# A change to a kernel

A Trainium2 kernel in raw Bass. Each change is traced through the code before it is run; then its result is given, and at the end why.

## The inputs

From the reference program:

~~~python
D_MODEL = 1024
BATCH = 1
SEQ = 512
DEPTH = 1
HEAD_DIM = 64
DSA_HEADS = 8
DSA_Q_RANK = 256
DSA_KV_RANK = 128
IDX_HEADS = 4
IDX_DIM = 64
DSA_TOPK_MAX = 256
MOBA_HEADS = 8
MOBA_BLOCK = 256
MOBA_TOPK = 3
D_FF = 2816
N_MOD = 9
DSA_Q_CHUNK = 128
MOBA_Q_CHUNK = 16
EPS = 1e-6
DSA_WIDTH = DSA_HEADS * HEAD_DIM
MOBA_WIDTH = MOBA_HEADS * HEAD_DIM
IN_SPLITS = (DSA_Q_RANK, DSA_KV_RANK, IDX_DIM, IDX_HEADS, MOBA_WIDTH, MOBA_WIDTH, MOBA_WIDTH, D_MODEL, D_MODEL)
IN_WIDTH = DSA_Q_RANK + DSA_KV_RANK + IDX_DIM + IDX_HEADS + 3 * MOBA_WIDTH + 2 * D_MODEL
kernel_name = "hybrid_dsa_moba_macaron_adaln"
_drawn_inputs = setup_inputs
def setup_inputs(seed: int = 0) -> dict:
    key = jax.random.key(seed)
    ks = jax.random.split(key, 32)
    def nrm(k, shape, scale):
        return jax.random.normal(k, shape, jnp.float32) * scale
    def gain(k, shape):
        return 1.0 + 0.02 * jax.random.normal(k, shape, jnp.float32)
    L = DEPTH
    return {
        "x": nrm(ks[0], (BATCH, SEQ, D_MODEL), 1.0),
        "c": nrm(ks[1], (BATCH, D_MODEL), 1.0),
        "w_ada": nrm(ks[2], (L, D_MODEL, N_MOD * D_MODEL), 0.1 * D_MODEL ** -0.5),
        "b_ada": nrm(ks[3], (L, N_MOD * D_MODEL), 0.01),
        "g_ffn1": gain(ks[4], (L, D_MODEL)),
        "w1_ffn1": nrm(ks[5], (L, D_MODEL, D_FF), D_MODEL ** -0.5),
        "w3_ffn1": nrm(ks[6], (L, D_MODEL, D_FF), D_MODEL ** -0.5),
        "w2_ffn1": nrm(ks[7], (L, D_FF, D_MODEL), D_FF ** -0.5),
        "g_mix": gain(ks[8], (L, D_MODEL)),
        "w_in": nrm(ks[9], (L, D_MODEL, IN_WIDTH), D_MODEL ** -0.5),
        "g_cq": gain(ks[10], (L, DSA_Q_RANK)),
        "g_ckv": gain(ks[11], (L, DSA_KV_RANK)),
        "g_kidx": gain(ks[12], (L, IDX_DIM)),
        "b_kidx": nrm(ks[13], (L, IDX_DIM), 0.01),
        "w_uq": nrm(ks[14], (L, DSA_Q_RANK, DSA_HEADS, HEAD_DIM), DSA_Q_RANK ** -0.5),
        "w_qidx": nrm(ks[15], (L, DSA_Q_RANK, IDX_HEADS, IDX_DIM), DSA_Q_RANK ** -0.5),
        "w_uk": nrm(ks[16], (L, DSA_KV_RANK, DSA_HEADS, HEAD_DIM), DSA_KV_RANK ** -0.5),
        "w_uv": nrm(ks[17], (L, DSA_KV_RANK, DSA_HEADS, HEAD_DIM), DSA_KV_RANK ** -0.5),
        "w_proj_dsa": nrm(ks[18], (L, DSA_WIDTH, D_MODEL), DSA_WIDTH ** -0.5),
        "w_proj_moba": nrm(ks[19], (L, MOBA_WIDTH, D_MODEL), MOBA_WIDTH ** -0.5),
        "w_out": nrm(ks[20], (L, D_MODEL, D_MODEL), D_MODEL ** -0.5),
        "g_ffn2": gain(ks[21], (L, D_MODEL)),
        "w1_ffn2": nrm(ks[22], (L, D_MODEL, D_FF), D_MODEL ** -0.5),
        "w3_ffn2": nrm(ks[23], (L, D_MODEL, D_FF), D_MODEL ** -0.5),
        "w2_ffn2": nrm(ks[24], (L, D_FF, D_MODEL), D_FF ** -0.5),
        "g_final": gain(ks[25], (D_MODEL,)),
    }
def setup_inputs(seed=0):
    import zlib
    import numpy as np
    out = dict(_drawn_inputs(seed))
    spreads = {}
    factors = {'g_ffn1': 2.668, 'g_ckv': 8.0, 'b_kidx': 2.989, 'g_ffn2': 7.078, 'g_final': 2.799}
    for name, (base, spread) in spreads.items():
        noise = np.random.default_rng([zlib.crc32(name.encode()), seed]).standard_normal(out[name].shape)
        drawn = base * np.exp(spread * noise) if base else spread * noise
        out[name] = __import__('jax').numpy.asarray(drawn.astype(out[name].dtype))
    for name, factor in factors.items():
        out[name] = (out[name] * factor).astype(out[name].dtype)
    return out
~~~

## The kernel

This version passes the check below. Parts that the changes do not touch are left out, as marked.

~~~python
from contextlib import ExitStack
import concourse.bass as bass
from concourse import mybir
F32 = mybir.dt.float32
F32R = mybir.dt.float32r
ALU = mybir.AluOpType
ACT = mybir.ActivationFunctionType
AX = mybir.AxisListType
P = 128
SEQ = 512
D_MODEL = 1024
D_FF = 2816
HEADS = 8
HEAD_DIM = 64
IDX_HEADS = 4
TOPK = 128
EPS = 1e-6
KD = D_MODEL // P
KF = D_FF // P
KH = KF // 2
QT = SEQ // P
HP = HEADS // 2
N_MOD = 9
RAW = 4
SPL = 2
U_UP = [0, 108]
U_DOWN = [44, 152]
U_LAT = 60
U_QKV = 64
U_GATE = 76
U_MERGE = 92
U_OUT = 100
QKV_COL = 452
R_BADA, R_G1, R_GM, R_G2, R_GF, R_CQ, R_CKV, R_C, R_GK, R_BK = 0, 72, 80, 88, 96, 104, 106, 107, 115, 116
N_ROWS = 117
ADA_FIRST = 2 * KD
ADA_GROUPS = 4
N_ADA = N_MOD * KD - ADA_FIRST
MASKED = -1.0e30
FUTURE = -3.0e38
TAKEN = -3.3e38
def build_layer(nc, x_in, c_in, w_ada, b_ada, g_ffn1, w1_ffn1, w3_ffn1, w2_ffn1, g_mix, w_in, g_cq, g_ckv,
                g_kidx, b_kidx, w_uq, w_qidx, w_uk, w_uv, w_proj_dsa, w_proj_moba, w_out, g_ffn2, w1_ffn2,
                w3_ffn2, w2_ffn2, g_final, out):
    ctx = ExitStack()
    with ctx:
        base = -(-nc.sbuf_base // 64) * 64
        def at(name, shape, offset, dt=F32):
            return nc.alloc_sbuf_tensor_at(name, [P] + shape, dt, offset=base + offset)
        raw = [at(f"raw{r}", [KH * P], r * 5632) for r in range(RAW)]
        w_hi = [at(f"w_hi{r}", [KH * P], 22528 + r * 5632, F32R) for r in range(SPL)]
        w_lo = [at(f"w_lo{r}", [KH * P], 33792 + r * 5632, F32R) for r in range(SPL)]
        xT = at("xT", [KD, SEQ], 45056)
        h_hi = at("h_hi", [KD, SEQ], 61440, F32R)
        h_lo = at("h_lo", [KD, SEQ], 77824, F32R)
        big = 94208
        g_hi = at("g_hi", [KF, SEQ], big, F32R)
        g_lo = at("g_lo", [KF, SEQ], big + 45056, F32R)
        tmp = at("tmp", [4, SEQ], big + 90112)
        nrm = at("nrm", [4, SEQ], big + 81920)
        ada = at("ada", [4, KD, P], big + 98304)
        ada0 = at("ada0", [ADA_GROUPS, KD, 4 * P], big)
        x_tok = at("x_tok", [QT, D_MODEL], big + 98304)
        x_sq = at("x_sq", [QT, D_MODEL], 77824)
        mod_row = at("mod_row", [2, SEQ], big + 65536)
        dq = at("dq", [HP, SEQ], big)
        dk = at("dk", [HP, SEQ], big + 8192)
        dv = at("dv", [QT, SEQ], big + 16384)
        qi = at("qi", [2, SEQ], big + 24576)
        ki = at("ki", [SEQ], big + 28672)
        score = at("score", [3, SEQ], big + 30720)
        dist = at("dist", [SEQ], big + 36864)
        mq = at("mq", [HP, SEQ], big + 38912)
        mk = at("mk", [HP, SEQ], big + 47104)
        mv = at("mv", [QT, SEQ], big + 55296)
# ... lines 76 to 81 left out
        max8 = at("max8", [3, 8], big + 73728)
        gate = [at(f"gate{g}", [SEQ], big + (75776 + 2048 * g if g < KD else 38912 + 2048 * (g - KD))) for g in range(2 * KD)]
        o_hi = [at(f"o_hi{p}", [SEQ], big + (92160 + 2048 * p if p < HP else 55296 + 2048 * (p - HP)), F32R)
                for p in range(2 * HP)]
        o_lo = [at(f"o_lo{p}", [SEQ], big + (100352 + 2048 * p if p < HP else (24576, 26624, 28672, 108544)[p - HP]), F32R)
                for p in range(2 * HP)]
        cq = at("cq", [2, SEQ], big + 75776)
# ... lines 89 to 105 left out
        mods = at("mods", [N_MOD * KD], msc + 2560)
        c_act = at("c_act", [KD], msc + 2880)
        a_mul = at("a_mul", [3, KD], msc + 2944)
        o_mul = at("o_mul", [3, KD], msc + 3072)
        stats = at("stats", [QT, 6], msc + 3200)
        mean = at("mean", [QT, 2], msc + 3328)
        k_rstd = at("k_rstd", [QT, 2], msc + 3392)
        widx = at("widx", [QT, IDX_HEADS], msc + 3456)
        nmax = at("nmax", [4, 1], msc + 3520)
        psumq = at("psumq", [4, 1], msc + 3552)
        rsum = at("rsum", [4, 1], msc + 3584)
        eps = at("eps", [1], msc + 3616)
        warm = at("warm", [1], msc + 3648)
        rtok = at("rtok", [QT], msc + 3680)
        tsum = at("tsum", [QT], msc + 3744)
        lat_rt = at("lat_rt", [2, QT], msc + 3712)
        ps = ctx.enter_context(nc.psum_tensor("ps", [P, 8, SEQ], F32))
        B_SUM, B_MOD = 4, 5
        def sem(name):
            return ctx.enter_context(nc.semaphore(name))
        x_in_sem = [sem(f"x_in{t}") for t in range(QT)]
        x_even = sem("x_even")
        s_rows = sem("s_rows")
        raw_in = [sem(f"raw_in{r}") for r in range(RAW)]
        hi_done = sem("hi_done")
        lo_done = sem("lo_done")
        unit_done = sem("unit_done")
        silu_done = sem("silu_done")
        g_done = sem("g_done")
        ghi_done = sem("ghi_done")
        glo_done = sem("glo_done")
        x_done = sem("x_done")
        tok_sum = sem("tok_sum")
        sq_done = sem("sq_done")
        acc_done = sem("acc_done")
        sum_done = sem("sum_done")
        sqrt_done = sem("sqrt_done")
        diag_done = sem("diag_done")
        row_done = sem("row_done")
        rstd_done = sem("rstd_done")
        u_done = sem("u_done")
        hhi_done = sem("hhi_done")
        hlo_done = sem("hlo_done")
        ada0_in = [[sem(f"ada0_in{r}_{half}") for half in range(2)] for r in range(ADA_GROUPS)]
        ada_in = [sem(f"ada_in{r}") for r in range(4)]
        ada_step = sem("ada_step")
        ada_sum = sem("ada_sum")
        ada_used = sem("ada_used")
        row_psum = sem("row_psum")
# ... lines 155 to 198 left out
        mg_y = sem("mg_y")
        yhi_done = sem("yhi_done")
        ylo_done = sem("ylo_done")
        fin_done = sem("fin_done")
        fin_psum = sem("fin_psum")
        fin_tok = sem("fin_tok")
        fin_act = sem("fin_act")
        fin_dve = sem("fin_dve")
        s_out = sem("s_out")
        def ktiles(w):
            return w.rearrange("(k p) n -> p k n", p=P)
        w_up = [[ktiles(w1_ffn1[0]), ktiles(w3_ffn1[0])], [ktiles(w1_ffn2[0]), ktiles(w3_ffn2[0])]]
        w_dn = [ktiles(w2_ffn1[0]), ktiles(w2_ffn2[0])]
        w_in_v, w_out_v = ktiles(w_in[0]), ktiles(w_out[0])
        w_pd_v, w_pm_v = ktiles(w_proj_dsa[0]), ktiles(w_proj_moba[0])
        w_ada_v = ktiles(w_ada[0])
        def nk_of(u):
            return KH if U_DOWN[0] <= u < U_LAT or u >= U_DOWN[1] else KD
        N_UNITS = U_DOWN[1] + 2 * KD
        def done(u):
            return u + 1 + SPL
        def split(u):
            return u + 1 + RAW
        def load_unit(sp, u, j, first, second, nk):
            sp.wait_ge(lo_done, u + 1)
            dst = raw[j][:, 0:nk * P].rearrange("p (k n) -> p k n", k=nk)
            m = first.shape[1]
            sp.dma_start(dst[:, 0:m], first).then_inc(raw_in[j], 16)
            sp.dma_start(dst[:, m:nk], second).then_inc(raw_in[j], 16)
        def load_cols(sp, u, j, w, col, k0, nk):
            m = nk // 2
            load_unit(sp, u, j, w[:, k0:k0 + m, bass.ds(col, P)], w[:, k0 + m:k0 + nk, bass.ds(col, P)], nk)
        def arrivals(u4):
            return 32 * (u4 + 1)
        def split_hi(act, u4, j, nk):
            act.wait_ge(raw_in[j], arrivals(u4))
            act.wait_ge(unit_done, 4 * u4 + j + 1)
            nc.scalar.activation(w_hi[j % SPL][:, 0:nk * P], raw[j][:, 0:nk * P], ACT.Copy).then_inc(hi_done, 1)
        def split_lo(dve, u4, j, nk):
            dve.wait_ge(hi_done, 4 * u4 + j + 1)
            nc.vector.tensor_tensor(w_lo[j % SPL][:, 0:nk * P], raw[j][:, 0:nk * P],
                                    w_hi[j % SPL][:, 0:nk * P].bitcast(F32), ALU.subtract).then_inc(lo_done, 1)
        def hi_u(act, u):
            if u < N_UNITS:
                split_hi(act, u // 4, u % 4, nk_of(u))
        def lo_u(dve, u):
            if u < N_UNITS:
                split_lo(dve, u // 4, u % 4, nk_of(u))
        def mm3(bank, j, kk, rhs_hi, rhs_lo, start, stop):
            hi = w_hi[j % SPL][:, kk * P:(kk + 1) * P]
            lo = w_lo[j % SPL][:, kk * P:(kk + 1) * P]
            nc.tensor.matmul(ps[:, bank, :], hi, rhs_hi, start=start, stop=False)
            nc.tensor.matmul(ps[:, bank, :], hi, rhs_lo, start=False, stop=False)
            return nc.tensor.matmul(ps[:, bank, :], lo, rhs_hi, start=False, stop=stop)
        def unit(bank, j, rhs_hi, rhs_lo, nk=KD, k0=0, start=True, stop=True):
            for kk in range(nk):
                last = mm3(bank, j, kk, rhs_hi[:, k0 + kk, :], rhs_lo[:, k0 + kk, :],
                           start and kk == 0, stop and kk == nk - 1)
            return last
        def act_square(act, n, k):
            act.wait_ge(x_done, KD * n + k + 1)
            if k >= 2:
                act.wait_ge(acc_done, 6 * (n - 1) + k - 1)
            nc.scalar.activation(tmp[:, k % 2, :], xT[:, k, :], ACT.Square).then_inc(sq_done, 1)
        def dve_square_sum(dve, n, k):
            if not 1 <= k < KD - 1:
                return
            dve.wait_ge(sq_done, KD * (n - 1) + k + 1)
            if k > 1:
                dve.wait_ge(acc_done, 6 * (n - 1) + k - 1)
            nc.vector.tensor_tensor(tmp[:, 2, :], tmp[:, 2 if k > 1 else 0, :], tmp[:, k % 2, :], ALU.add)\
                .then_inc(acc_done, 1)
        def pe_keep_busy(count):
            for _ in range(count):
                nc.tensor.matmul(ps[:, 7, 0:P], ident[:, :], ones[:, :], start=True, stop=True)
        def pe_token_sums(pe, n):
            pe.wait_ge(acc_done, 6 * n)
            pe.wait_ge(sq_done, KD * n)
            for t in range(QT):
                nc.tensor.matmul(ps[:, B_SUM, t:t + 1], tmp[:, 2, t * P:(t + 1) * P], ones[:, 0:1], start=True, stop=False)
                last = nc.tensor.matmul(ps[:, B_SUM, t:t + 1], tmp[:, (KD - 1) % 2, t * P:(t + 1) * P], ones[:, 0:1],
                                        start=False, stop=True)
            last.then_inc(sum_done, 1)
        def pe_sum(pe, n):
            if n:
                pe_keep_busy(8)
                pe_token_sums(pe, n)
                pe_keep_busy(6)
            pe.wait_ge(diag_done, n + 1)
            nc.tensor.matmul(ps[:, B_SUM, :], ones[:, :], tmp[:, 3, :], start=True, stop=True).then_inc(row_done, 1)
            if n:
                pe_keep_busy(10)
        def act_warm(act, func):
            act.wait_ge(const_done, 2)
            nc.scalar.activation(warm[:, :], eps[:, :], func)
        def act_sqrt(act, n):
            if n:
                act.wait_ge(sum_done, n)
            else:
                act.wait_ge(tok_sum, QT)
            nc.scalar.activation(rtok[:, :], ps[:, B_SUM, 0:QT] if n else tsum[:, :], ACT.Sqrt, bias=eps[:, :], scale=1.0 / D_MODEL)\
                .then_inc(sqrt_done, 1)
        def dve_diag(dve, dst, r, done_sem, count):
            nc.vector.reciprocal(r, r).then_inc(rstd_done, 1)
            dve.wait_ge(rstd_done, count)
            nc.vector.tensor_tensor(dst.rearrange("p (t n) -> p t n", t=QT), ident[:, :].unsqueeze(1).broadcast_to([P, QT, P]),
                                    r.unsqueeze(2).broadcast_to([P, QT, P]), ALU.mult).then_inc(done_sem, 1)
        def dve_rstd(dve, n):
            dve.wait_ge(sqrt_done, n + 1)
            dve_diag(dve, tmp[:, 3, :], rtok[:, :], diag_done, n + 1 + (2 if n > 1 else 0))
            dve.wait_ge(row_done, n + 1)
        def dve_scaled(n, k):
            nc.vector.scalar_tensor_tensor(nrm[:, k % 4, :], ps[:, B_SUM, :], a_mul[:, n, k:k + 1], xT[:, k, :],
                                           ALU.mult, ALU.mult).then_inc(u_done, 1)
        def dve_low(dve, n, k):
            dve.wait_ge(hhi_done, KD * n + k + 1)
            nc.vector.scalar_tensor_tensor(h_lo[:, k, :], nrm[:, k % 4, :], mods[:, 24 * n + k:24 * n + k + 1],
                                           h_hi[:, k, :].bitcast(F32), ALU.add, ALU.subtract).then_inc(hlo_done, 1)
        def dve_h(dve, n):
            dve_rstd(dve, n)
            dve_scaled(n, 0)
            for k in range(1, KD):
                dve_scaled(n, k)
                dve_low(dve, n, k - 1)
            dve_low(dve, n, KD - 1)
        def act_h(act, n):
            act_sqrt(act, n)
            for k in range(KD):
                act.wait_ge(u_done, KD * n + k + 1)
                nc.scalar.activation(h_hi[:, k, :], nrm[:, k % 4, :], ACT.Identity,
                                     bias=mods[:, 24 * n + k:24 * n + k + 1]).then_inc(hhi_done, 1)
            if n == 2:
                act_warm(act, ACT.Silu)
        def load_rows(eng, vectors):
            for r, src in vectors:
                v = src[0].rearrange("(r n) -> r n", n=P)
                eng.dma_start(rows[r:r + v.shape[0], :], v).then_inc(s_rows, 16)
        def sp_ffn(sp, f, first):
            with sp.Fori(first, KF // 2) as i:
                for j in range(4):
                    load_cols(sp, U_UP[f] + 4 * i + j, j, w_up[f][j % 2], i * (2 * P) + (j // 2) * P, 0, KD)
            with sp.Fori(0, KD // 2) as i:
                for j in range(4):
                    load_cols(sp, U_DOWN[f] + 4 * i + j, j, w_dn[f], i * (2 * P) + (j // 2) * P, (j % 2) * KH, KH)
        def pe_ada(pe, n, slot):
            pe.wait_ge(ada_sum, n + 1)
            nc.tensor.matmul(ps[:, B_MOD, bass.ds(n + ADA_FIRST, 1)], ada_acc[:, slot, :], ones[:, 0:1],
                             start=True, stop=True).then_inc(ada_used, 1)
        def pe_first_pair(pe, u, ready, at_, bank=0):
            lag = 5
            pe.wait_ge(lo_done, split(u))
            for kk in range(KD + lag):
                for q, k in ((0, kk), (1, kk - lag)):
                    if q == 0 and k < KD:
                        pe.wait_ge(ready, at_ + k + 1)
                    if q == 1 and k == 0:
                        pe.wait_ge(lo_done, split(u + 1))
                    if 0 <= k < KD:
                        last = mm3(bank + q, u + q, k, h_hi[:, k, :], h_lo[:, k, :], k == 0, k == KD - 1)
                        if k == KD - 1:
                            last.then_inc(unit_done, 1)
        def pe_ffn(pe, f):
            def up(i, j):
                pe.wait_ge(lo_done, U_UP[f] + 4 * i + j + 1 + RAW)
                if j % 2 == 0:
                    pe.wait_ge(g_done, KF * f + 2 * i + j // 2 + 1)
                unit(j, j, h_hi, h_lo).then_inc(unit_done, 1)
            pe_first_pair(pe, U_UP[f], hlo_done, KD * 2 * f)
            for j in range(4):
                if j >= 2:
                    up(0, j)
                if f == 0 and j:
                    pe_ada(pe, j - 1, (j - 1) % 2)
            with pe.Fori(1, KF // 2) as i:
# ... lines 373 to 378 left out
            def down(i, with_ada, tiles):
                for j in range(4):
                    pe.wait_ge(lo_done, U_DOWN[f] + 4 * i + j + 1 + RAW)
                    if j % 2 == 0:
                        pe.wait_ge(g_done, KF * (f + 1) + 1)
                        pe.wait_ge(x_done, KD * (1 + 2 * f) + 2 * i + j // 2 - 1)
                    pe.wait_ge(glo_done, KF * f + KH * (j % 2 + 1))
                    unit(j // 2, j, g_hi, g_lo, nk=KH, k0=KH * (j % 2), start=j % 2 == 0, stop=j % 2 == 1)\
                        .then_inc(unit_done, 1)
                    if with_ada:
                        pe.wait_ge(mod_done, 1)
                        pe_ada(pe, 2 * KF + 4 * i + j, j % 2)
                    if j in tiles:
                        pe_token_major(pe, 2 * i + j // 2 - 1, (j // 2 + 1) % 2)
            if f == 0:
                with pe.Fori(0, KD // 2 - 1) as i:
                    down(i, True, ())
                down(KD // 2 - 1, False, ())
            else:
                down(0, False, (2,))
                with pe.Fori(1, KD // 2) as i:
                    down(i, False, (0, 2))
                pe_token_major(pe, KD - 1, (KD - 1) % 2)
        def pe_token_major(pe, d, slot):
            pe.wait_ge(fin_done, d + 1)
            pe.wait_ge(g_done, 2 * KF + 2)
            for t in range(QT):
                last = nc.tensor.transpose(ps[:, 2 + slot, t * P:(t + 1) * P], fin[:, slot, t * P:(t + 1) * P], ident[:, :])
            last.then_inc(fin_psum, 1)
        def act_pair(act, f, i, jp, nk):
            u = U_UP[f] + 4 * i + 2 * jp
            pair = KF * f + 2 * i + jp
            act.wait_ge(unit_done, u + 1 + SPL)
            act.wait_ge(g_done, pair + 1)
            nc.scalar.activation(tmp[:, jp, :], ps[:, 2 * jp, :], ACT.Silu).then_inc(silu_done, 1)
            split_hi(act, U_UP[f] // 4 + i + (jp == 1), (2 * jp + 2) % 4, nk)
            split_hi(act, U_UP[f] // 4 + i + (jp == 1), (2 * jp + 3) % 4, nk)
            act.wait_ge(g_done, pair + 1 + 2)
            nc.scalar.activation(g_hi[:, bass.ds(2 * i + jp, 1), :], tmp[:, 2 + jp:3 + jp, :],
                                 ACT.Copy).then_inc(ghi_done, 1)
            if f == 0:
                for j in (2 * jp, 2 * jp + 1):
                    act_ada(act, 4 * i + j + 4, j)
        def act_ada(act, n, slot):
            if not isinstance(n, int) or n >= 4:
                act.wait_ge(ada_sum, n - 3)
            act.dma_start(ada[:, slot], w_ada_v[:, :, bass.ds(n * P + ADA_FIRST * P, P)]).then_inc(ada_in[slot], 16)
        def dve_pair(dve, f, i, jp, nk):
            pair = KF * f + 2 * i + jp
            for q in (2, 3):
                split_lo(dve, U_UP[f] // 4 + i + (jp == 1), (2 * jp + q) % 4, nk)
            dve.wait_ge(silu_done, pair + 1)
            dve.wait_ge(unit_done, U_UP[f] + 4 * i + 2 * jp + 2 + SPL)
            nc.vector.tensor_tensor(tmp[:, 2 + jp, :], tmp[:, jp, :], ps[:, 2 * jp + 1, :],
                                    ALU.mult).then_inc(g_done, 1)
            dve.wait_ge(ghi_done, pair + 1)
            nc.vector.tensor_tensor(g_lo[:, bass.ds(2 * i + jp, 1), :], tmp[:, 2 + jp:3 + jp, :],
                                    g_hi[:, bass.ds(2 * i + jp, 1), :].bitcast(F32), ALU.subtract).then_inc(glo_done, 1)
        def pairs(eng, f, step):
            with eng.Fori(0, KF // 2 - 1) as i:
                step(eng, f, i, 0, KD)
                step(eng, f, i, 1, KD)
            step(eng, f, KF // 2 - 1, 0, KD)
            step(eng, f, KF // 2 - 1, 1, KH)
        def act_down(act, f):
            for d in range(KD):
                hi_u(act, U_DOWN[f] + 2 * d + 2)
                if f == 0 and d < 4:
                    act_ada(act, 2 * KF + 4 + 2 * d, (2 * d) % 4)
                    act_ada(act, 2 * KF + 5 + 2 * d, (2 * d + 1) % 4)
                if d == KD - 1:
                    act_warm(act, ACT.Sqrt)
                act_square(act, 1 + 2 * f, d)
                if f:
                    act_final(act, d)
                hi_u(act, U_DOWN[f] + 2 * d + 3)
        def act_final(act, d):
            if d >= 2:
                act.wait_ge(fin_psum, d - 1)
            nc.scalar.activation(fin[:, d % 2, :], xT[:, d, :], ACT.Copy, scale=cols[:, R_GF + d:R_GF + d + 1])\
                .then_inc(fin_done, 1)
            if d:
                act_token_major(act, d - 1)
        def act_token_major(act, d):
            act.wait_ge(fin_psum, d + 1)
            nc.scalar.activation(out_tok[:, :, d * P:(d + 1) * P], ps[:, 2 + d % 2, :].rearrange("p (t n) -> p t n", t=QT),
                                 ACT.Copy).then_inc(fin_tok, 1)
        def residual(dve, n, d, bank):
            nc.vector.scalar_tensor_tensor(xT[:, d, :], ps[:, bank, :], o_mul[:, n, d:d + 1], xT[:, d, :],
                                           ALU.mult, ALU.add).then_inc(x_done, 1)
        def dve_down(dve, f):
            if f == 0:
                dve_gate(dve)
            for d in range(KD):
                lo_u(dve, U_DOWN[f] + 2 * d + 2)
                dve_square_sum(dve, 1 + 2 * f, d - 1)
                dve.wait_ge(unit_done, done(U_DOWN[f] + 2 * d + 1))
                residual(dve, 2 * f, d, d % 2)
                lo_u(dve, U_DOWN[f] + 2 * d + 3)
        def dve_gate(dve):
            dve.wait_ge(ada_used, 2 + 2 * KF)
            nc.vector.tensor_tensor(mods[:, 16:24], ps[:, B_MOD, 16:24], cols[:, 16:24], ALU.add).then_inc(mod_done, 1)
            dve.wait_ge(mod_done, 1)
            nc.vector.tensor_scalar(o_mul[:, 0, :], mods[:, 16:24], 0.5, 0.5, ALU.mult, ALU.add).then_inc(mod_done, 1)
            dve.wait_ge(mod_done, 2)
        def dve_mods(dve):
            dve.wait_ge(ada_used, 2 + N_MOD * KD - ADA_FIRST)
            nc.vector.tensor_tensor(mods[:, 24:72], ps[:, B_MOD, 24:72], cols[:, 24:72], ALU.add).then_inc(mod_done, 1)
            dve.wait_ge(mod_done, 3)
            nc.vector.tensor_scalar(o_mul[:, 1, :], mods[:, 40:48], 1.0, None, ALU.add).then_inc(mod_done, 1)
            nc.vector.tensor_scalar(o_mul[:, 2, :], mods[:, 64:72], 0.5, 0.5, ALU.mult, ALU.add).then_inc(mod_done, 1)
            for n, r in ((1, R_GM), (2, R_G2)):
                nc.vector.scalar_tensor_tensor(a_mul[:, n, :], mods[:, 24 * n + 8:24 * n + 16], 1.0, cols[:, r:r + KD],
                                               ALU.add, ALU.mult).then_inc(mod_done, 1)
            dve.wait_ge(mod_done, 7)
        steps = [(b, hp, e, c) for b in range(2) for hp in range(HP) for e in range(2) for c in range(QT)]
        NST = len(steps)
        B_S, B_T, B_O = (0, 1), (2, 3), (6, 7)
        OUT_BANK = (2, 3, 0, 1)
        GATE_TILES = 2 * KD * KD
        gate_tiles, given = [], 0
        for n in range(NST + 5):
            take = min(3 if n < 18 else 2 if n < 46 else 1, GATE_TILES - given)
            gate_tiles.append(range(given, given + take))
            given += take
        assert given == GATE_TILES
        def gates_ended(n):
            return [i // KD for i in gate_tiles[n] if i % KD == KD - 1] if 0 <= n < NST + 5 else []
        def mod0_col(r):
            return (KD if r % 2 == 0 else 0) + 4 * (r // 2)
        def mod0_before(r):
            return 3 * (r // 2) + 2 * (r % 2)
        block = ctx.enter_context(nc.Block())
        @block.sync
        def _(sp):
            load_rows(sp, ((R_C, c_in), (R_BADA, b_ada), (R_G1, g_ffn1), (R_GM, g_mix), (R_G2, g_ffn2)))
            for t in range(QT):
                sp.dma_start(x_tok[:, t, :], x_in[0, t * P:(t + 1) * P, :]).then_inc(x_in_sem[t], 16)
            def ada_group(r):
                c = (r // 2) * 4 * P + (D_MODEL if r % 2 == 0 else 0)
                for half in range(2):
                    k = half * KD // 2
                    sp.dma_start(ada0[:, r, k:k + KD // 2, :], w_ada_v[:, k:k + KD // 2, c:c + 4 * P])\
                        .then_inc(ada0_in[r][half], 16)
            ada_group(0)
            ada_group(1)
            for j in range(2):
                load_cols(sp, j, j, w_up[0][j], 0, 0, KD)
            ada_group(2)
            ada_group(3)
            for j in range(2):
                load_cols(sp, 2 + j, 2 + j, w_up[0][j], P, 0, KD)
            sp_ffn(sp, 0, 1)
            for q in range(4):
                load_cols(sp, U_LAT + q, q, w_in_v, q * P, 0, KD)
            for q in range(4):
                load_cols(sp, U_QKV + q, q, w_in_v, QKV_COL + q * P, 0, KD)
            sp.wait_ge(unit_done, done(U_LAT - 1))
            sp.dma_start(s_uq[:], w_uq[0].rearrange("(k p) h d -> p k (h d)", p=P)).then_inc(small_in, 16)
            sp.dma_start(s_qidx[:], w_qidx[0].rearrange("(k p) h d -> p k (h d)", p=P)).then_inc(small_in, 16)
            sp.dma_start(s_uk[:], w_uk[0].rearrange("p h d -> p (h d)")).then_inc(small_in, 16)
            sp.dma_start(s_uv[:], w_uv[0].rearrange("p h d -> p (h d)")).then_inc(small_in, 16)
            with sp.Fori(0, 6) as i:
                for j in range(4):
                    load_cols(sp, U_QKV + 4 + 4 * i + j, j, w_in_v, i * (4 * P) + (QKV_COL + (4 + j) * P), 0, KD)
            for q in range(KD):
                load_unit(sp, U_MERGE + q, q % 4, w_pd_v[:, :, q * P:(q + 1) * P], w_pm_v[:, :, q * P:(q + 1) * P], KD)
            for q in range(KD):
                load_cols(sp, U_OUT + q, q % 4, w_out_v, q * P, 0, KD)
            sp_ffn(sp, 1, 0)
            for t in range(QT):
                sp.wait_ge(fin_act if t % 2 == 0 else fin_dve, t // 2 + 1)
                sp.dma_start(out[0, t * P:(t + 1) * P, :], out_tok[:, t, :]).then_inc(s_out, 16)
            sp.wait_ge(s_out, 16 * QT)
        @block.tensor
        def _(pe):
            pe.sem_inc(unit_done, SPL)
            pe.sem_inc(ada_used, 2)
            pe.wait_ge(s_rows, 16 * 12)
# ... lines 558 to 568 left out
            def group_row(r):
                pe.wait_ge(ada0_in[r][1], 16)
                for k in range(KD // 2, KD):
                    nc.tensor.matmul(ps[0:1, 6 + r % 2, :], c_act[:, k:k + 1], ada0[:, r, k, :], start=k == KD // 2, stop=False)
            def group_columns(r):
                pe.wait_ge(dve_ada, KD // 2 * (r + 1))
                nc.tensor.matmul(ps[0:1, 6 + r % 2, :], ones[:, 0:1], ada0[:, r, KD // 2 - 1, :], start=False, stop=True)\
                    .then_inc(row_psum, 1)
                pe.wait_ge(row_copied, r + 1)
                if r:
                    pe.wait_ge(mod0_done, mod0_before(r - 1) + 1)
                for q in range(4):
                    n = mod0_col(r) + q
                    last = nc.tensor.matmul(ps[:, B_MOD, n:n + 1], mod_row[0:1, r % 2, q * P:(q + 1) * P], ones[0:1, 0:1],
                                            start=True, stop=True)
                last.then_inc(ada0_sum, 1)
# ... lines 585 to 597 left out
            def single(u):
                pe.wait_ge(lo_done, split(u))
                if u >= U_LAT + 4:
                    pe.wait_ge(evac, u - U_LAT - 3)
                for kk in range(KD):
                    last = mm3(u % 4, u, kk, h_hi[:, kk, :], h_lo[:, kk, :], kk == 0, kk == KD - 1)
                last.then_inc(unit_done, 1)
            pe_first_pair(pe, U_LAT, hlo_done, KD)
            single(U_LAT + 2)
            single(U_LAT + 3)
            single(U_QKV)
            single(U_QKV + 1)
# ... lines 610 to 633 left out
            for n in range(14):
# ... lines 635 to 637 left out
                if n < 6:
                    for r in range(2):
                        w = s_qidx[:, r, n * P:(n + 1) * P] if n < 2 else s_uq[:, r, (n - 2) * P:(n - 1) * P]
                        last = nc.tensor.matmul(ps[:, bank, :], w, cq[:, r, :], start=r == 0, stop=r == 1)
                elif n < 10:
                    last = nc.tensor.matmul(ps[:, bank, :], s_uk[:, (n - 6) * P:(n - 5) * P], ckv[:, :], start=True, stop=True)
                else:
                    last = nc.tensor.matmul(ps[:, bank, :], ckv[:, (n - 10) * P:(n - 9) * P], s_uv[:, :], start=True, stop=True)
                last.then_inc(prj_psum, 1)
# ... lines 647 to 660 left out
            def value_tile(t):
                if t == 0:
                    pe.wait_ge(evac, 16)
                if t >= 2:
                    pe.wait_ge(vt_done, t - 1)
                for hp in range(HP):
                    last = nc.tensor.transpose(ps[:, B_O[t % 2], hp * P:(hp + 1) * P], mvT[:, hp, t * P:(t + 1) * P], ident[:, :])
                last.then_inc(vt_psum, 1)
            def gate_tile(i):
                g, kk = i // KD, i % KD
                if kk == 0:
                    pe.wait_ge(lo_done, split(U_GATE + g))
                    if g < 2:
                        pe.wait_ge(is_relu, 3 * IDX_HEADS)
                    else:
                        pe.wait_ge(evac, 16 + g - 1)
                last = mm3(4 + g % 2, g, kk, h_hi[:, kk, :], h_lo[:, kk, :], kk == 0, kk == KD - 1)
                if kk == KD - 1:
                    last.then_inc(unit_done, 1)
            def scores(n):
                b, hp, e, c = steps[n]
                q, k = ((mq, mk), (dq, dk))[b]
                if n >= 2:
                    pe.wait_ge(s_used, n - 1)
                o = 64 * e
                nc.tensor.matmul(ps[:, B_S[n % 2], 0:(c + 1) * P], q[o:o + 64, hp, c * P:(c + 1) * P],
                                 k[o:o + 64, hp, 0:(c + 1) * P], start=True, stop=True).then_inc(s_psum, 1)
            def transposes(n):
                c = steps[n][3]
                pe.wait_ge(p_done, n + 1)
                if n >= 2:
                    pe.wait_ge(pt_done, n - 1)
                for s in range(c + 1):
                    last = nc.tensor.transpose(ps[:, B_T[n % 2], s * P:(s + 1) * P], prob[n % 4][:, s * P:(s + 1) * P], ident[:, :])
                last.then_inc(pt_psum, 1)
            def values(n):
# ... lines 697 to 700 left out
                if n == 0:
                    pe.wait_ge(vt_done, QT)
                if pair >= 2 and e == 0 and c == 0:
                    pe.wait_ge(olo_done, pair - 1)
                for s in range(c + 1):
# ... lines 706 to 722 left out
            for q in range(KD):
                pe.wait_ge(lo_done, split(U_MERGE + q))
                if q < 2:
                    pe.wait_ge(evac, 31 + q)
                else:
                    pe.wait_ge(mg_free, 2 * (q - 1))
                for half in (1, 0):
                    for kk in range(HP):
                        tile = (1 - half) * HP + kk
                        pe.wait_ge(olo_done, 2 * HP if half == 0 else HP)
                        last = mm3(4 * half + q % 2, q, half * HP + kk, o_hi[tile][:, :], o_lo[tile][:, :], kk == 0, kk == HP - 1)
                last.then_inc(unit_done, 1)
            pe_first_pair(pe, U_OUT, ylo_done, 0, OUT_BANK[0])
            for q in range(2, KD):
                pe.wait_ge(lo_done, split(U_OUT + q))
                if q < 4:
                    pe.wait_ge(mg_free, 2 * KD)
                else:
                    pe.wait_ge(x_done, 2 * KD + q - 3)
                unit(OUT_BANK[q % 4], q, h_hi, h_lo).then_inc(unit_done, 1)
# ... lines 743 to 746 left out
        def _(act):
# ... lines 748 to 759 left out
            for k in range(0, KD, 2):
                act.wait_ge(xt_psum, k + 1)
                nc.scalar.activation(xT[:, k, :], ps[:, k % 4, :], ACT.Copy).then_inc(x_even, 1)
            def row_copy(r):
                act.wait_ge(row_psum, r + 1)
                nc.scalar.activation(mod_row[0:1, r % 2, :], ps[0:1, 6 + r % 2, :], ACT.Copy).then_inc(row_copied, 1)
            row_copy(0)
            row_copy(1)
            for k in range(KD):
                act.wait_ge(u_done, k + 1)
                act.wait_ge(mod0_done, mod0_before(2 if k < 4 else 4))
                nc.scalar.activation(h_hi[:, k, :], nrm[:, k % 4, :], ACT.Identity, bias=mods[:, k:k + 1]).then_inc(hhi_done, 1)
                if k == 3:
# ... lines 773 to 780 left out
            act_h(act, 1)
            def copy_out(u, dst, func=ACT.Copy, scale=1.0):
                act.wait_ge(unit_done, done(u))
                nc.scalar.activation(dst, ps[:, u % 4, :], func, scale=scale).then_inc(evac, 1)
            def relus():
                n = 0
                for c in range(1, QT):
                    for h in range(IDX_HEADS):
                        act.wait_ge(is_psum, n + 1)
                        if n >= 3:
                            act.wait_ge(is_acc, n - 2)
                        nc.scalar.activation(relu[:, n % 3, 0:(c + 1) * P], ps[:, 4 + n % 3, 0:(c + 1) * P], ACT.Relu,
                                             scale=(IDX_HEADS * 64) ** -0.5).then_inc(is_relu, 1)
                        n += 1
            lat = [cq[:, 0, :], cq[:, 1, :], ckv[:, :], kiw[:, :]]
            for q in range(16):
                if q == 11:
                    relus()
                u = U_LAT + q
                hi_u(act, u + 2)
                if q < 4:
                    copy_out(u, lat[q])
                else:
                    hp = (q - 4) % HP
                    dst = (mq, mk, mvT)[(q - 4) // HP]
                    if q == 12:
                        act.wait_ge(prj_psum, 14)
                    copy_out(u, dst[:, hp, :], scale=HEAD_DIM ** -0.5 if q < 8 else 1.0)
                if q == 6:
                    act.wait_ge(lat_psum, 1)
# ... lines 811 to 815 left out
            def exps(n):
                c = steps[n][3]
                act.wait_ge(m_done, n + 1)
                nc.scalar.activation(prob[n % 4][:, 0:(c + 1) * P], prob[n % 4][:, 0:(c + 1) * P], ACT.Exp,
                                     bias=nmax[:, n % 4, :], accum_out=psumq[:, n % 4, :]).then_inc(e_done, 1)
            def copies(n):
                c = steps[n][3]
                act.wait_ge(pt_psum, n + 1)
                if n >= 2:
                    act.wait_ge(pv_done, n - 1)
                nc.scalar.activation(probT[:, n % 2, 0:(c + 1) * P], ps[:, B_T[n % 2], 0:(c + 1) * P], ACT.Copy)\
                    .then_inc(pt_done, 1)
            def o_high(pair):
                act.wait_ge(pv_done, 8 * (pair + 1))
                nc.scalar.activation(o_hi[pair][:, :], ps[:, B_O[pair % 2], :], ACT.Copy).then_inc(ohi_done, 1)
            for n in range(NST + 5):
                if 3 <= n < NST + 3:
                    copies(n - 3)
                if n < NST:
                    exps(n)
                if n >= 12 and (n - 12) % 8 == 0:
                    o_high((n - 12) // 8)
                for g in gates_ended(n - 1):
                    hi_u(act, U_GATE + g + 2)
                    nc.scalar.activation(gate[g][:, :], ps[:, 4 + g % 2, :], ACT.Copy).then_inc(evac, 1)
            def sigmoids(q):
                for g in (q, KD + q):
                    nc.scalar.activation(gate[g][:, :], gate[g][:, :], ACT.Sigmoid).then_inc(sg_done, 1)
            act.wait_ge(evac, 32)
            sigmoids(0)
            for q in range(KD):
# ... lines 847 to 849 left out
                act.wait_ge(mg_y, q + 1)
                nc.scalar.activation(h_hi[:, q, :], mrg[:, q % 2, 2, :], ACT.Copy).then_inc(yhi_done, 1)
            for q in range(KD):
                if q == KD - 1:
# ... lines 854 to 865 left out
            for t in (0, 2):
                nc.scalar.activation(out_tok[:, t, :], out_tok[:, t, :], ACT.Copy, scale=rtok[:, t:t + 1]).then_inc(fin_act, 1)
        @block.vector
        def _(dve):
# ... lines 870 to 883 left out
            def ada_chain(r):
                dve.wait_ge(ada0_in[r][0], 16)
                nc.vector.tensor_scalar(ada0[:, r, 0, :], ada0[:, r, 0, :], c_act[:, 0:1], None, ALU.mult).then_inc(dve_ada, 1)
                for k in range(1, KD // 2):
                    dve.wait_ge(dve_ada, KD // 2 * r + k)
                    nc.vector.scalar_tensor_tensor(ada0[:, r, k, :], ada0[:, r, k, :], c_act[:, k:k + 1], ada0[:, r, k - 1, :],
                                                   ALU.mult, ALU.add).then_inc(dve_ada, 1)
# ... lines 891 to 931 left out
            dve.wait_ge(lat_dve, 9)
            nc.vector.tensor_scalar(k_rstd[:, :, 0], mean[:, :, 1], EPS, None, ALU.add).then_inc(lat_dve, 1)
            lo_u(dve, U_QKV + 4)
            dve.wait_ge(lat_act, 3)
# ... lines 936 to 959 left out
            for n in range(14):
                dve.wait_ge(prj_psum, n + 1)
                if 2 <= n < 6:
                    nc.vector.tensor_scalar(dst[n], ps[:, 4 + n % 3, :], HEAD_DIM ** -0.5, None, ALU.mult).then_inc(prj_free, 1)
                else:
                    nc.vector.tensor_copy(dst[n], ps[:, 4 + n % 3, :]).then_inc(prj_free, 1)
            lo_u(dve, U_QKV + 8)
            n = 0
            for c in range(1, QT):
                w = (c + 1) * P
                for h in range(IDX_HEADS):
                    sc = score[:, c - 1, 0:w]
                    dve.wait_ge(is_relu, n + 1)
                    if h == 0:
                        nc.vector.tensor_scalar(sc, relu[:, n % 3, 0:w], widx[:, c, 0:1], None, ALU.mult).then_inc(is_acc, 1)
                    else:
                        dve.wait_ge(is_acc, n)
# ... lines 977 to 979 left out
            def select(i):
                for c in range(3):
                    dve.wait_ge(tk_step, 3 * i + 1 + c)
                    row = score[:, c, 0:(c + 2) * P]
                    if i % 2 == 0:
                        nc.vector.max(max8[:, c, :], row).then_inc(tk_step, 1)
                    else:
                        nc.vector.match_replace(row, max8[:, c, :], row, TAKEN).then_inc(tk_step, 1)
# ... lines 988 to 994 left out
            def mask():
                tk = 3 + 6 * 16
                dve.wait_ge(tk_step, tk)
                for c in range(3):
                    w = (c + 2) * P
                    nc.vector.tensor_scalar(score[:, c, 0:w], score[:, c, 0:w], TAKEN, MASKED, ALU.not_equal, ALU.mult)\
                        .then_inc(tk_step, 1)
                for c in range(3):
                    w = (c + 2) * P
                    dve.wait_ge(tk_step, tk + 1 + c)
                    nc.vector.tensor_tensor(score[:, c, 0:w], score[:, c, 0:w], dist[:, SEQ - w:SEQ], ALU.add).then_inc(tk_step, 1)
                dve.wait_ge(tk_step, tk + 6)
            def biased(n):
                b, hp, e, c = steps[n]
                w = (c + 1) * P
                slope = 2.0 ** (-8.0 * (2 * hp + e + 1) / HEADS)
                d = score[:, c - 1, 0:w] if b and c else dist[:, SEQ - w:SEQ]
                dve.wait_ge(s_psum, n + 1)
                if n >= 4:
                    dve.wait_ge(pt_psum, n - 3)
                nc.vector.scalar_tensor_tensor(prob[n % 4][:, 0:w], d, slope, ps[:, B_S[n % 2], 0:w],
                                               ALU.mult, ALU.add).then_inc(s_used, 1)
                dve.wait_ge(s_used, n + 1)
                nc.vector.tensor_reduce(nmax[:, n % 4, :], prob[n % 4][:, 0:w], AX.X, ALU.max, negate=True).then_inc(m_done, 1)
            def normalise(n):
                w = (steps[n][3] + 1) * P
                dve.wait_ge(e_done, n + 1)
                nc.vector.reciprocal(rsum[:, n % 4, :], psumq[:, n % 4, :]).then_inc(r_done, 1)
                dve.wait_ge(r_done, n + 1)
                nc.vector.tensor_scalar(prob[n % 4][:, 0:w], prob[n % 4][:, 0:w], rsum[:, n % 4, :], None,
                                        ALU.mult).then_inc(p_done, 1)
            def o_low(pair):
                dve.wait_ge(ohi_done, pair + 1)
                nc.vector.tensor_tensor(o_lo[pair][:, :], ps[:, B_O[pair % 2], :], o_hi[pair][:, :].bitcast(F32),
                                        ALU.subtract).then_inc(olo_done, 1)
            dve.wait_ge(dist_done, 2)
            for n in range(NST + 5):
# ... lines 1032 to 1047 left out
            for q in range(KD):
# ... lines 1049 to 1056 left out
                dve.wait_ge(yhi_done, q + 1)
                nc.vector.tensor_tensor(h_lo[:, q, :], m[:, 2, :], h_hi[:, q, :].bitcast(F32), ALU.subtract).then_inc(ylo_done, 1)
            for q in range(KD):
                dve_square_sum(dve, 2, q - 1)
# ... lines 1061 to 1070 left out
            for t in (1, 3):
                nc.vector.tensor_scalar(out_tok[:, t, :], out_tok[:, t, :], rtok[:, t:t + 1], None, ALU.mult).then_inc(fin_dve, 1)
        @block.gpsimd
        def _(pool):
            nc.gpsimd.memset(ident[:, :], 1.0).then_inc(const_step, 1)
            pool.wait_ge(const_step, 1)
            nc.gpsimd.affine_select(out=ident[:, :], in_=ident[:, :], compare_op=ALU.is_equal, fill=0.0, base=0,
                                    pattern=[[-1, P]], channel_multiplier=1).then_inc(const_done, 1)
            def column_tile(a, last_out, step, at_, wait_last=None):
                nc.gpsimd.tensor_tensor(a, a, c_act[:, :].unsqueeze(2).broadcast_to([P, KD, P]), ALU.mult)\
                    .then_inc(step, 1)
                for r, m in enumerate((4, 2)):
                    pool.wait_ge(step, at_ + r + 1)
                    nc.gpsimd.tensor_tensor(a[:, 0:m, :], a[:, 0:m, :], a[:, m:2 * m, :], ALU.add).then_inc(step, 1)
                pool.wait_ge(step, at_ + 3)
                if wait_last is not None:
                    pool.wait_ge(*wait_last)
                return nc.gpsimd.tensor_tensor(last_out, a[:, 0, :], a[:, 1, :], ALU.add)
            def chunk(i, n, j, arrival):
                pool.wait_ge(ada_in[j], arrival)
                column_tile(ada[:, j], ada_acc[:, j % 2, :], ada_step, 3 * n, (ada_used, n + 1)).then_inc(ada_sum, 1)
# ... lines 1092 to 1111 left out
_INS = ["x", "c", "w_ada", "b_ada", "g_ffn1", "w1_ffn1", "w3_ffn1", "w2_ffn1", "g_mix", "w_in", "g_cq", "g_ckv",
        "g_kidx", "b_kidx", "w_uq", "w_qidx", "w_uk", "w_uv", "w_proj_dsa", "w_proj_moba", "w_out", "g_ffn2",
        "w1_ffn2", "w3_ffn2", "w2_ffn2", "g_final"]
def kernel(**inputs):
# ... lines 1116 to 1121 left out
    for name in _INS:
        a = _np.ascontiguousarray(inputs[name])
        arrays[f"in_{name}"] = a
        args.append(nc.dram_tensor(f"in_{name}", a.shape, _mybir.dt.from_np(a.dtype), kind="ExternalInput").ap())
    args.append(nc.dram_tensor("out_x", inputs["x"].shape, _mybir.dt.float32, kind="ExternalOutput").ap())
# ... lines 1127 to 1130 left out
~~~

## The check

Each version is built for the chip and then run in the instruction-level simulator with its race detector on. The run must end, and the outputs must be finite and agree with the reference within bounds. A version can fail by a data race, a semaphore race, a deadlock, NaN or inf, wrong values, a read of memory that it has not written, or a refusal by the build. The simulator fills memory that was never written with NaN and refuses most reads of bytes that still belong to an earlier tile. The race detector takes semaphore waits and drains, with what follows from them, as order. Queue order serves between TensorE's matmuls and transposes, except in the row-tile case below; on another engine it does not order a compute instruction's write after an earlier compute instruction's read, whatever the distance. It also counts as data races, when nothing orders them, two engines on one PSUM bank and 32-partition quadrant, reads included; two matmuls from different row tiles of one tiling mode into one bank and quadrant; and two Pool instructions in which different Q7 cores both read or both write the same 16 partitions, the cores being counted from each operand's start partition. A wait on an engine's compute instruction covers its earlier compute instructions. Most reads of SBUF or PSUM bytes last written under another tensor's name are refused, padding included.

## Change 1, to the kernel above

~~~diff
--- before.py
+++ after.py
@@ -48,6 +48,7 @@
         def at(name, shape, offset, dt=F32):
             return nc.alloc_sbuf_tensor_at(name, [P] + shape, dt, offset=base + offset)
         raw = [at(f"raw{r}", [KH * P], r * 5632) for r in range(RAW)]
+        raw2 = [at(f"raw2_{b}", [KH * 2 * P], b * 2 * 5632) for b in range(2)]
         w_hi = [at(f"w_hi{r}", [KH * P], 22528 + r * 5632, F32R) for r in range(SPL)]
         w_lo = [at(f"w_lo{r}", [KH * P], 33792 + r * 5632, F32R) for r in range(SPL)]
         xT = at("xT", [KD, SEQ], 45056)
@@ -127,6 +128,8 @@
         x_even = sem("x_even")
         s_rows = sem("s_rows")
         raw_in = [sem(f"raw_in{r}") for r in range(RAW)]
+        first_in = [sem(f"first_in{r}") for r in range(2)]
+        raw2_in = [sem(f"raw2_in{b}") for b in range(2)]
         hi_done = sem("hi_done")
         lo_done = sem("lo_done")
         unit_done = sem("unit_done")
@@ -220,7 +223,7 @@
         def split(u):
             return u + 1 + RAW
         def load_unit(sp, u, j, first, second, nk):
-            sp.wait_ge(lo_done, u + 1)
+            sp.wait_ge(lo_done, split(U_LAT - (2 if j < 2 else 1)) if u < U_LAT + 4 else u + 1)
             dst = raw[j][:, 0:nk * P].rearrange("p (k n) -> p k n", k=nk)
             m = first.shape[1]
             sp.dma_start(dst[:, 0:m], first).then_inc(raw_in[j], 16)
@@ -228,22 +231,44 @@
         def load_cols(sp, u, j, w, col, k0, nk):
             m = nk // 2
             load_unit(sp, u, j, w[:, k0:k0 + m, bass.ds(col, P)], w[:, k0 + m:k0 + nk, bass.ds(col, P)], nk)
-        def arrivals(u4):
-            return 32 * (u4 + 1)
-        def split_hi(act, u4, j, nk):
-            act.wait_ge(raw_in[j], arrivals(u4))
+        def raw2_view(b, nk):
+            return raw2[b][:, 0:nk * 2 * P].rearrange("p (k n) -> p k n", k=nk)
+        def load_pair(sp, u, b, w, col, k0, nk):
+            sp.wait_ge(lo_done, u - 2 + 1 + RAW)
+            sp.dma_start(raw2_view(b, nk), w[:, k0:k0 + nk, bass.ds(col, 2 * P)]).then_inc(raw2_in[b], 16)
+        def load_first(sp, j):
+            m = (j // 2) * P
+            sp.dma_start(raw2_view(j % 2, KD)[:, :, m:m + P], w_up[0][j % 2][:, :, m:m + P])\
+                .then_inc(first_in[j] if j < 2 else raw2_in[j - 2], 16)
+        def raw_of(f, j, nk):
+            if f is None:
+                return raw[j][:, 0:nk * P].rearrange("p (k n) -> p k n", k=nk)
+            return raw2_view(j % 2, nk)[:, :, (j // 2) * P:(j // 2 + 1) * P]
+        def tiles_of(w, nk):
+            return w[:, 0:nk * P].rearrange("p (k n) -> p k n", k=nk)
+        ROUNDS = U_LAT // 4
+        ROUNDS_MIX = (U_UP[1] - U_LAT) // 4
+        def split_hi(act, f, u4, j, nk):
+            if f is None:
+                act.wait_ge(raw_in[j], 32 * (u4 - ROUNDS + 1))
+            elif isinstance(u4, int) and u4 == 0 and j < 2:
+                act.wait_ge(first_in[j], 16)
+            else:
+                act.wait_ge(raw2_in[j % 2], 16 * (u4 - (ROUNDS_MIX if f else 0) + 1))
             act.wait_ge(unit_done, 4 * u4 + j + 1)
-            nc.scalar.activation(w_hi[j % SPL][:, 0:nk * P], raw[j][:, 0:nk * P], ACT.Copy).then_inc(hi_done, 1)
-        def split_lo(dve, u4, j, nk):
+            nc.scalar.activation(tiles_of(w_hi[j % SPL], nk), raw_of(f, j, nk), ACT.Copy).then_inc(hi_done, 1)
+        def split_lo(dve, f, u4, j, nk):
             dve.wait_ge(hi_done, 4 * u4 + j + 1)
-            nc.vector.tensor_tensor(w_lo[j % SPL][:, 0:nk * P], raw[j][:, 0:nk * P],
-                                    w_hi[j % SPL][:, 0:nk * P].bitcast(F32), ALU.subtract).then_inc(lo_done, 1)
+            nc.vector.tensor_tensor(tiles_of(w_lo[j % SPL], nk), raw_of(f, j, nk), tiles_of(w_hi[j % SPL], nk).bitcast(F32),
+                                    ALU.subtract).then_inc(lo_done, 1)
+        def ffn_of(u):
+            return 0 if u < U_LAT else 1 if u >= U_UP[1] else None
         def hi_u(act, u):
             if u < N_UNITS:
-                split_hi(act, u // 4, u % 4, nk_of(u))
+                split_hi(act, ffn_of(u), u // 4, u % 4, nk_of(u))
         def lo_u(dve, u):
             if u < N_UNITS:
-                split_lo(dve, u // 4, u % 4, nk_of(u))
+                split_lo(dve, ffn_of(u), u // 4, u % 4, nk_of(u))
         def mm3(bank, j, kk, rhs_hi, rhs_lo, start, stop):
             hi = w_hi[j % SPL][:, kk * P:(kk + 1) * P]
             lo = w_lo[j % SPL][:, kk * P:(kk + 1) * P]
@@ -335,11 +360,11 @@
                 eng.dma_start(rows[r:r + v.shape[0], :], v).then_inc(s_rows, 16)
         def sp_ffn(sp, f, first):
             with sp.Fori(first, KF // 2) as i:
-                for j in range(4):
-                    load_cols(sp, U_UP[f] + 4 * i + j, j, w_up[f][j % 2], i * (2 * P) + (j // 2) * P, 0, KD)
+                for b in range(2):
+                    load_pair(sp, U_UP[f] + 4 * i + b, b, w_up[f][b], i * (2 * P), 0, KD)
             with sp.Fori(0, KD // 2) as i:
-                for j in range(4):
-                    load_cols(sp, U_DOWN[f] + 4 * i + j, j, w_dn[f], i * (2 * P) + (j // 2) * P, (j % 2) * KH, KH)
+                for b in range(2):
+                    load_pair(sp, U_DOWN[f] + 4 * i + b, b, w_dn[f], i * (2 * P), b * KH, KH)
         def pe_ada(pe, n, slot):
             pe.wait_ge(ada_sum, n + 1)
             nc.tensor.matmul(ps[:, B_MOD, bass.ds(n + ADA_FIRST, 1)], ada_acc[:, slot, :], ones[:, 0:1],
@@ -411,8 +436,8 @@
             act.wait_ge(unit_done, u + 1 + SPL)
             act.wait_ge(g_done, pair + 1)
             nc.scalar.activation(tmp[:, jp, :], ps[:, 2 * jp, :], ACT.Silu).then_inc(silu_done, 1)
-            split_hi(act, U_UP[f] // 4 + i + (jp == 1), (2 * jp + 2) % 4, nk)
-            split_hi(act, U_UP[f] // 4 + i + (jp == 1), (2 * jp + 3) % 4, nk)
+            split_hi(act, f, U_UP[f] // 4 + i + (jp == 1), (2 * jp + 2) % 4, nk)
+            split_hi(act, f, U_UP[f] // 4 + i + (jp == 1), (2 * jp + 3) % 4, nk)
             act.wait_ge(g_done, pair + 1 + 2)
             nc.scalar.activation(g_hi[:, bass.ds(2 * i + jp, 1), :], tmp[:, 2 + jp:3 + jp, :],
                                  ACT.Copy).then_inc(ghi_done, 1)
@@ -426,7 +451,7 @@
         def dve_pair(dve, f, i, jp, nk):
             pair = KF * f + 2 * i + jp
             for q in (2, 3):
-                split_lo(dve, U_UP[f] // 4 + i + (jp == 1), (2 * jp + q) % 4, nk)
+                split_lo(dve, f, U_UP[f] // 4 + i + (jp == 1), (2 * jp + q) % 4, nk)
             dve.wait_ge(silu_done, pair + 1)
             dve.wait_ge(unit_done, U_UP[f] + 4 * i + 2 * jp + 2 + SPL)
             nc.vector.tensor_tensor(tmp[:, 2 + jp, :], tmp[:, jp, :], ps[:, 2 * jp + 1, :],
@@ -522,12 +547,12 @@
                         .then_inc(ada0_in[r][half], 16)
             ada_group(0)
             ada_group(1)
-            for j in range(2):
-                load_cols(sp, j, j, w_up[0][j], 0, 0, KD)
+            load_first(sp, 0)
+            load_first(sp, 1)
             ada_group(2)
             ada_group(3)
-            for j in range(2):
-                load_cols(sp, 2 + j, 2 + j, w_up[0][j], P, 0, KD)
+            load_first(sp, 2)
+            load_first(sp, 3)
             sp_ffn(sp, 0, 1)
             for q in range(4):
                 load_cols(sp, U_LAT + q, q, w_in_v, q * P, 0, KD)
~~~

### Trace

1. The diff, hunk by hunk.
 - Adds `raw2[b]`, 11 * 256 * 4 = 11264 bytes at b * 11264, over raw[0..1] and raw[2..3].
 - Adds semaphores `first_in[0..1]` and `raw2_in[0..1]`.
 - `load_unit` waits on a new `lo_done` value for u < 64.
 - Adds `load_pair`, `load_first`, `raw_of`, `tiles_of` and `ffn_of`. `split_hi` and `split_lo` take `f` and three-dimensional views.
 - `sp_ffn` issues two pair loads per round in place of eight DMAs.
 - `act_pair` and `dve_pair` pass `f`.
 - The sync start uses `load_first(0..3)`.

2. Space and names. `raw2[0]` covers bytes 0 to 11263 and `raw2[1]` covers 11264 to 22527; `w_hi` begins at 22528. No space is added. FFN units 0 to 59 and 108 upward write and read under `raw2`. Units 60 to 107 write and read under `raw`. `ffn_of` gives 0 below 60, None for 60 to 107 and 1 from U_UP[1] = 108, which matches the loads.

3. Mapping of a unit to bytes. Up unit j formerly took `w_up[f][j % 2]` at column i * 256 + (j // 2) * 128. The pair load for b = j % 2 brings 256 columns at i * 256, and `raw_of` takes columns (j // 2) * P. These agree. Down unit j took rows (j % 2) * KH and column block j // 2; `load_pair(..., b * KH, KH)` with the same view agrees. `load_first(sp, j)` puts columns m to m + 128 of w_up[0][j % 2] in the same place of the view, so the four starting pieces are disjoint.

4. Is a pair overwritten while still in use? The old wait `lo_done >= u + 1` stood for the low split of unit u - 4, so the count begins at RAW and `split(v)` means that v is split.
 - Round 1, b = 0: u = 4 waits for 7 = split(2), the last user of raw2[0] in round 0. With b = 1, u = 5 waits for split(3).
 - Middle, i = 5, b = 1: u = 21 waits for split(19), the last odd unit of round 4.
 - First down pair: u = 44 waits for split(42), and u = 45 for split(43).
 - The low split waits on `hi_done`, so both readers are covered, unit 0's and 1's earlier reads included. No overwrite arises.

5. The change from FFN to mix. Units 60 and 61 write raw[0] and raw[1], inside raw2[0], last read by unit 58; the wait is split(60 - 2). Units 62 and 63 write inside raw2[1], last read by unit 59; the wait is split(59). Unit 64 onward needs u + 1. Going back, u = 108 waits for split(106), past units 104 and 105 in raw[0] and raw[1]. u = 109 waits for split(107), past 106 and 107. Both are sufficient.

6. Arrival counts.
 - Round 0: j < 2 waits `first_in[j]` at 16, and j >= 2 waits `raw2_in[j % 2]` at 16, met by `load_first(2)` and `load_first(3)`.
 - Round 10 needs 176: one start load and ten loop loads. Down adds four, 240 at round 14.
 - FFN1 starts at u4 = 27: 16 * (27 - 12 + 1) = 256, the sixteenth load. Its last round is 41: 16 * 30 = 480, from 15 + 15 loads.
 - Mix: u4 = 15 gives 32 * (15 - 15 + 1) = 32, and u4 = 26 gives 384 from twelve rounds of two DMAs.
 No count is short or over.

7. Can two DMAs in flight share a count? The Trainium skill's DMA page warns that increments of two DMAs on one semaphore can mix. Each `load_pair` on `raw2_in[b]` waits for a split that itself followed the previous arrival, so only one is in flight. The round 0 pieces for j < 2 have their own semaphores, which removes the only case where two would overlap. `raw_in` keeps its two DMAs, awaited at the full 32.

8. Can it deadlock? The high split of v waits `unit_done >= v + 1`, which is unit v - 2 finished. The load for 4i + b waits for the split of 4i + b - 2, whose data came a round earlier. Unit 60 waits on 58, and 64 on 60. All waits point to lower units, and sync's `done(U_LAT - 1)` needs no later load. The chain is acyclic.

9. Operands. The activation reads [P, nk, 128] at row step 256 and writes [P, nk, 128] dense. The subtraction has the same shapes, in SBUF from partition 0, so its inputs share a quadrant. `tiles_of(...).bitcast(F32)` is a same-width view, like the one already used on `g_hi[:, bass.ds(...), :]`. The DMA sides are [128, nk, 256] or [128, 8, 128], float32, with contiguous last dims and no cast, hence fit for the sync queue.

10. Loop expressions. Does Python branch on a symbolic value? `split_hi` guards with `isinstance(u4, int)`, and `act_ada` does the same. `load_unit` has no guard: `if u < U_LAT + 4`. In `with sp.Fori(0, 6) as i`, u is U_QKV + 4 + 4 * i + j, an expression whose values run from 68 to 91, so every value makes the comparison false. If the comparison resolves that way, the wait is u + 1, as before. If the builder gives an always-true condition object, the wait is split(58) = 63 or split(59) = 64 and the QKV loads would overwrite unread raw tiles. If it raises, the build stops. The printed lines do not say which, and the Trainium skill does not say.

11. Left-out lines. The kernel setup is partly hidden, including the first calls of `hi_u` and `lo_u`. The diff changes none of them, and both helpers keep their signatures.

12. Weighing. Every address, wait value and count closes. The riskiest new access is the write of raw[0] and raw[1] by units 60 and 61 over raw2[0], closed by `split(U_LAT - (2 if j < 2 else 1))`. What remains is the unguarded comparison in step 10, which depends on the builder; a bad result there would show as a data race at unit 68, or as a refusal. For all real values the branch is right, so the forecast is a narrow pass.

Verdict before the run: it passes the check (chance of passing: 60 in 100).

### Result

The version passed the check.

## Why change 1 passed

A near version failed with a data race:

~~~text
RaceCondition: Single-core race (core 0)
READ(raw2_0_53) without proper synchronization with prior op WRITE(raw2_0_53) that updates first_in2 to 16, but this READ only waited on first_in2 >= 0. The prior op is SDMA packets on HWDGE queue of SP (qSPDynamicHW) engines 0,1,2,3,4,5,6,7,8,9,10,11,12,13,14,15 (#19 on engine 0).
Prior Instruction I-178 :  SP DMACopy out=[dt.float32@raw2_0_53_set+128:[[2816, 128], [256, 8], [1, 128]]] in=[dt.float32@in_w1_ffn1_set+128:[[2816, 128], [360448, 8], [1, 128]]] queue=qSPDynamicHW mode=Copy oob_is_err=True cce_op=AluOpType.bypass single_packet=False ant_dge_precooked=True  update:S[first_in2]+=16
[cut]
~~~

From that version to this one:

~~~diff
--- before.py
+++ after.py
@@ -129,5 +129,5 @@
         s_rows = sem("s_rows")
         raw_in = [sem(f"raw_in{r}") for r in range(RAW)]
-        first_in = [sem(f"first_in{r}") for r in range(4)]
+        first_in = [sem(f"first_in{r}") for r in range(2)]
         raw2_in = [sem(f"raw2_in{b}") for b in range(2)]
         hi_done = sem("hi_done")
@@ -239,5 +239,6 @@
         def load_first(sp, j):
             m = (j // 2) * P
-            sp.dma_start(raw2_view(j % 2, KD)[:, :, m:m + P], w_up[0][j % 2][:, :, m:m + P]).then_inc(first_in[j], 16)
+            sp.dma_start(raw2_view(j % 2, KD)[:, :, m:m + P], w_up[0][j % 2][:, :, m:m + P])\
+                .then_inc(first_in[j] if j < 2 else raw2_in[j - 2], 16)
         def raw_of(f, j, nk):
             if f is None:
@@ -251,8 +252,8 @@
             if f is None:
                 act.wait_ge(raw_in[j], 32 * (u4 - ROUNDS + 1))
-            elif isinstance(u4, int) and u4 == 0:
+            elif isinstance(u4, int) and u4 == 0 and j < 2:
                 act.wait_ge(first_in[j], 16)
             else:
-                act.wait_ge(raw2_in[j % 2], 16 * (u4 - (ROUNDS_MIX if f else 0)))
+                act.wait_ge(raw2_in[j % 2], 16 * (u4 - (ROUNDS_MIX if f else 0) + 1))
             act.wait_ge(unit_done, 4 * u4 + j + 1)
             nc.scalar.activation(tiles_of(w_hi[j % SPL], nk), raw_of(f, j, nk), ACT.Copy).then_inc(hi_done, 1)
~~~

The easiest place to break is the first trip of the FFN loop. With f = 0 and jp = 0, `act_pair` calls `split_hi` for units 2 and 3 with `U_UP[f] // 4 + i + (jp == 1)`. The loop variable comes from `eng.Fori`, so `isinstance(u4, int)` is false even where i is 0, and the `else` branch serves round 0.

The near version signalled those two pieces on `first_in[2]` and `first_in[3]`, but that branch waited for `16 * (u4 - ...)` on `raw2_in`, which is 0 in round 0. The message shows it: the DMA into `raw2_0_53_set+128` from `in_w1_ffn1` is `load_first(sp, 2)`. It raises `first_in2` to 16, and a read waited only for `first_in2 >= 0`. The reader's instruction is cut off; it is likely unit 2's high split.

In this version `.then_inc(first_in[j] if j < 2 else raw2_in[j - 2], 16)` makes these pieces the first arrivals on `raw2_in`, and the `+ 1` makes the same loop instruction wait for 16 in round 0. Round 1 waits for 32: the start piece plus one `load_pair`. That `load_pair` first waits for `lo_done` 7 (unit 2) or 8 (unit 3), so the two increments on one semaphore are not in flight together. The rule that a DMA must be awaited at its full increment comes from the Trainium skill's DMA page; the race comes from the message.

On a chip. No chip run of this version is shown, and a pass in the simulator leaves that open.

The trace in hindsight. The forecast was right. Step 6 decided it, with step 7: units 2 and 3 wait for 16 on `raw2_in`, met by `load_first(2)` and `load_first(3)`, and later counts recount to 176, 240, 256, 480 and 384. Step 6 did not say that round 0 of j >= 2 is reached inside a loop, where the `isinstance` test fails, and step 12 ranked units 60 and 61 as the riskiest access instead. Step 10's doubt about `if u < U_LAT + 4` rested on a guess about the builder; the pass shows that it built and that no race arose there, so the comparison likely came out false for units 68 to 91. Step 11 rested on left-out lines.

To carry over. When a load's first round is peeled off onto its own semaphores, check which consumers of that round run inside a device loop: there an `isinstance(..., int)` branch can go untaken, as in this kernel, and some other wait must then cover trip 0.
